# A change to a kernel

A Trainium2 kernel in raw Bass. Each change is traced through the code before it is run; then its result is given, and at the end why.

## The inputs

From the reference program:

~~~python
D_MODEL = 1024
BATCH = 1
SEQ = 256
DEPTH = 2
N_MEM = 256
EPS = 1e-6
A_WIDTH = 512
CONV_WIDTH = 3
POOL_WINDOWS = (2, 4, 8, 16)
POOL_GROUP = 128
B_WIDTH = 512
C_HEADS = 8
C_LATENT = 128
C_HEAD_DIM = 64
IDX_HEADS = 8
IDX_DIM = 64
DSA_TOPK_MAX = 256
Q_BLOCK = 128
REL_BUCKETS = 32
REL_MAX_DIST = 128
D_HEADS = 4
D_KEY = 128
D_VAL = 128
CHUNK = 64
X_HEADS = 4
X_HEAD_DIM = 256
N_KEYS = 128
N_EXPERTS = 16384
PEER_HEADS = 8
PEER_QDIM = 256
PEER_HALF = 128
PEER_TOPK = 16
PEER_BLOCK = 128
EVEN_SPLITS = (512, 512, 512, 512)
ODD_SPLITS = (1024, 128, 512, 64, 8, 512, 512, 512, 512)
EVEN_IN = 2048
ODD_IN = 3784
MIX_WIDTH = 1024
BLOCK = 128
MLA_HEADS = 8
MLA_Q_LORA = 256
MLA_KV_LORA = 128
MLA_NOPE = 64
MLA_ROPE = 32
MLA_V = 64
ROPE_BASE = 10000.0
DIL_HEADS = 8
DIL_HEAD_DIM = 64
DIL_PATTERNS = ((128, 1), (512, 4), (2048, 16))
SWA_Q_HEADS = 16
SWA_KV_HEADS = 2
SWA_HEAD_DIM = 64
SWA_WINDOW = 128
D_FF = -(-8 * D_MODEL // (3 * 256)) * 256
N_ODD = DEPTH // 2
def setup_inputs(seed=0):
    out = dict(first_inputs(seed))
    for name, value in second_inputs(seed + 1).items():
        if name != "x":
            out[name + "_2"] = value
    return out
def setup_inputs(seed=0):
    import zlib
    import numpy as np
    out = dict(_drawn_inputs(seed))
    spreads = {}
    factors = {'even_pool_scale': 2.901,
     'odd_kv_norm': 8.0,
     'odd_hg_norm': 6.684,
     'mem_norm': 5.988,
     'xattn_norm': 7.456,
     'peer_norm': 4.487,
     'e_q_norm_2': 7.498,
     'e_kv_norm_2': 4.002,
     'ffn_norm_2': 2.745,
     'o_sinks_2': 3.558}
    for name, (base, spread) in spreads.items():
        noise = np.random.default_rng([zlib.crc32(name.encode()), seed]).standard_normal(out[name].shape)
        drawn = base * np.exp(spread * noise) if base else spread * noise
        out[name] = __import__('jax').numpy.asarray(drawn.astype(out[name].dtype))
    for name, factor in factors.items():
        out[name] = (out[name] * factor).astype(out[name].dtype)
    return out
~~~

## The kernel

This version passes the check below. Parts that the changes do not touch are left out, as marked.

~~~python
from contextlib import ExitStack
import concourse.bass as bass
from concourse import mybir
import numpy as np
P = 128
T = 256
NT = T // P
D = 1024
DC = D // P
EPS = 1e-6
BLK = 1024
SLOTS = 2
NBUF = 4
BANKS = 4
ALL_BANKS = 8
# ... lines 16 to 18 left out
N_KEYS = 128
# ... lines 20 to 22 left out
D_FF = 2816
# ... lines 24 to 42 left out
NORMS = [("mix0", DC, "mix_norm", 0), ("mem", DC, "mem_norm", 0), ("x0", DC, "xattn_norm", 0),
# ... lines 44 to 47 left out
NORM_NO = {n[0]: i for i, n in enumerate(NORMS)}
ADDS = {"mix0": "even_out", "x0": "x0o", "peer0": None, "mix1": "odd_out", "x1": "x1o", "peer1": None,
        "mix2": "e_out", "ffn0": "ffn0d", "mix3": "o_out", "ffn1": "ffn1d"}
def attention_items(kind):
    heads = {"x0": 4, "x1": 4, "dsa": 8, "mla": 16, "swa": 16}[kind]
# ... lines 53 to 58 stand in the diff
        groups.append((key, reader))
    def lin(name, n, reader, per=1):
        for m in range(n):
# ... lines 62 to 97 left out
    def peer(l):
# ... lines 99 to 106 left out
                for f in range(2):
                    g((p + "s", tt, b, f), "act")
        if l == 0:
# ... lines 110 to 120 stand in the diff
        g(("even_in", m), "act")
        blocks.append((("even_in", m, 0), ("even_in", m)))
        if m == 7:
# ... lines 124 to 209 left out
def build_stacks(nc, x, mem, vecs, cst, w_stream, iw_w, sinks, rel_bias, c_cnt, c_neg, c_masks, c_bucket,
                 c_rope, c_dil, c_swa, out):
    groups, blocks = plan_groups()
    NO = {key: n for n, (key, _) in enumerate(groups)}
    BNO = {key: n for n, (key, _) in enumerate(blocks)}
    reader = ["dve" if r == "both" else r for _, r in groups]
    both_no = {key: n for n, key in enumerate(key for key, r in groups if r == "both")}
    assert len(NO) == len(groups) and len(BNO) == len(blocks)
    seen, rank = {"act": 0, "dve": 0}, []
    for r in reader:
        seen[r] += 1
# ... lines 221 to 228 stand in the diff
        turn = (turn + 1) % ALL_BANKS
    with ExitStack() as ctx:
        def sb(name, shape, dt=F32):
            return ctx.enter_context(nc.sbuf_tensor(name, shape, dt))
        def sem(name):
            return ctx.enter_context(nc.semaphore(name))
        def stage(*wanted):
            with ExitStack() as scope:
                held = [scope.enter_context(nc.sbuf_tensor(name, [P] + list(shape), dt)) for name, shape, dt in wanted]
                return [t[tuple([slice(None)] * (len(w[1]) + 1))] for t, w in zip(held, wanted)]
        AR = 32768 - DC * T
        h = stage(("h_before", [AR], F32), ("h", [DC, T], F32))[1]
        (gates,) = stage(("gates", [N_KEYS, T], F32))
# ... lines 242 to 278 left out
        hg_o = hg_A.rearrange("p (a b) -> p a b", a=4)
        ml_cq, ml_ckv, ml_kr, ml_qB, ml_kB, ml_vB, ml_nH, ml_nL, ml_q, ml_k, ml_vA, ml_rope, ml_t, ml_neg, \
            ml_dil, ml_nf = stage(
# ... lines 282 to 288 left out
                                          ("sw_bias", [32, 256], F32))
        ff_s, ff_f, ff_aH, ff_aL = stage(("ff_s", [2, 256], F32), ("ff_f", [2, 256], F32),
                                         ("ff_aH", [FC, 256], F32R), ("ff_aL", [FC, 256], F32R))
# ... lines 292 to 305 stand in the diff
        snk = sb("snk", [P, 16])
# ... lines 307 to 317 stand in the diff
        hn, memn, pr_q, wgt = (hnH, hnL), (memH, memL), (pr_qH, pr_qL), (wgtH, wgtL)
        ident, ones, iota = con[:, 0:128], con[:, 128:256], con[:, 256:384]
        def V(name, c):
            return vec[:, VOFF[name] + c:VOFF[name] + c + 1]
# ... lines 322 to 326 left out
        group_done = sem("group_done")
        read_by = {"act": sem("read_by_act"), "dve": sem("read_by_dve")}
        bank_high = sem("bank_high")
        slot_in = [sem(f"slot_in{i}") for i in range(SLOTS)]
        w_high, w_low = sem("w_high"), sem("w_low")
        v_done = sem("v_done")
        values, highs = sem("values"), sem("highs")
        sq_done, hn_done, h_ready = sem("sq_done"), sem("hn_done"), sem("h_ready")
        chain_v, chain_a = sem("chain_v"), sem("chain_a")
        x_in, mem_in, con_in, cst_in, cnt_in, odd_in_s, rb_in, ml_in, sw_in = [
            sem(n) for n in ("x_in", "mem_in", "tables_in", "small_weights_in", "cnt_in", "odd_consts_in", "relb_in", "mla_consts_in",
                             "swa_bias_in")]
        h_parked, h_back_in, kv_back_in = [sem(n) for n in ("h_parked", "h_back_in", "x1_kv_back_in")]
        kv_parked = [sem(f"x1_kv_parked{i}") for i in range(2)]
        zero_done, ev_y, pooled = sem("zero_done"), sem("ev_y"), sem("pooled")
# ... lines 342 to 347 stand in the diff
        ho_sq_s, silu_s, hg_y = sem("ho_squares"), sem("hg_silu"), sem("hg_y")
        ckv_sq_s, ckvn_s, rel_used = sem("ckv_sq"), sem("ckvn"), sem("rel_used")
        cq_sq_s, mla_n, mla_qk, ff_low = sem("cq_sq"), sem("mla_normed"), sem("mla_qk"), sem("ff_low")
        eps_set, sink_set = sem("eps_set"), sem("sink_set")
        out_done = sem("out_done")
        def freed_by(b):
# ... lines 354 to 375 stand in the diff
            return ring[:, b // 2 % SLOTS, b % 2 * BLK:(b % 2 + 1) * BLK]
        fed = {}
        def feed(eng, n):
            if id(eng) not in fed:
                return
            nxt, split, own = fed[id(eng)]
            while nxt < len(blocks) and (nxt < NBUF or last_read(nxt - NBUF) < n):
                if own(nxt):
                    split(eng, nxt)
                nxt += 1
            fed[id(eng)][0] = nxt
        def read_of(eng, key):
            n = NO[key]
            feed(eng, n)
            eng.wait_ge(read_by[reader[n]], rank[n])
# ... lines 391 to 395 left out
        for kind in ("x0", "dsa", "x1", "mla", "swa"):
# ... lines 397 to 413 left out
        def probs_done(eng, kind, j):
            if kind in ("x0", "x1"):
                read_of(eng, (kind, "S", j))
            else:
                feed(eng, NO[(kind, "S", j)])
# ... lines 419 to 425 stand in the diff
        block = ctx.enter_context(nc.Block())
        @block.sync
        def _(sp):
# ... lines 429 to 433 left out
            for p in range(SLOTS):
                sp.dma_start(ring[:, p, :], w_stream[p]).then_inc(slot_in[p], 16)
            with sp.Fori(1, npairs // SLOTS) as i:
                for slot in range(SLOTS):
                    sp.wait_ge(w_low, i * (2 * SLOTS) + (2 * slot + 2 - 2 * SLOTS))
                    sp.dma_start(ring[:, slot, :].unsqueeze(1), w_stream[bass.ds(i * SLOTS + slot, 1)].rearrange(
                        "a p n -> p a n")).then_inc(slot_in[slot], 16)
# ... lines 441 to 445 left out
        def _(pool):
            pool.dma_start(mem_raw, mem).then_inc(mem_in, 16)
            for dst, src in ((iww[:, :, :], iw_w), (snk[:, :], sinks),
# ... lines 449 to 455 stand in the diff
                pool.wait_ge(read_by["dve"], rank[NO[(f"x{l}o", DC - 1)]])
                pool.dma_start(h_dram[l], h).then_inc(h_parked, 16)
                fed[id(pool)] = [pools[l].start, split_low, lambda b: b in pools[l]]
                for m in range(8, 16):
                    feed(pool, NO[(f"peer{l}q", m)])
                if l == 0:
# ... lines 462 to 464 left out
                    for hh in range(2):
                        for tt in range(NT):
# ... lines 467 to 477 stand in the diff
            pool.dma_start(od_neg, c_neg).then_inc(odd_in_s, 16)
            pool.dma_start(hg_mask, c_masks).then_inc(odd_in_s, 16)
            pool.dma_start(hg_QL0.unsqueeze(1)[0:32, :, 0:512], c_bucket.unsqueeze(1)).then_inc(odd_in_s, 16)
# ... lines 481 to 491 left out
            for tt in range(NT):
                src = bass.AP(tensor=relb_dram.tensor, offset=T - 1 - tt * P, ap=[[8 * 512 - 1, P], [512, 8], [1, T]])
# ... lines 494 to 507 left out
        def _(pe):
            at = [0]
# ... lines 510 to 516 left out
            def reused(n):
                if before[n] is not None:
                    pe.wait_ge(read_by[reader[before[n]]], rank[before[n]])
# ... lines 520 to 525 left out
            def product(dst, left, right, start, stop):
                (lh, ll), (rh, rl) = left, right
                pe.matmul(dst, lh, rh, start=start, stop=False, skip_group_check=True)
                pe.matmul(dst, lh, rl, start=False, stop=False, skip_group_check=True)
                return pe.matmul(dst, ll, rh, start=False, stop=stop, skip_group_check=True)
            def both(pair, *ix):
                return pair[0][ix], pair[1][ix]
# ... lines 533 to 625 left out
            def peer(l):
                p = f"peer{l}"
                rms(p)
                for b in range(2):
                    lin(p + "q", range(8 * b, 8 * b + 8), hn, first=(lambda k: normed(p, k)) if b == 0 else None)
                    read_of(pe, (p + "q", 8 * b + 7))
                    for tt in range(NT):
                        for f in range(2):
                            ps = bank((p + "s", tt, b, f))
                            for j in range(4):
                                hp = 4 * f + j
                                last = product(ps[:, j * P:(j + 1) * P],
                                               both(pr_q, FULL, 8 * b + hp, slice(tt * P, (tt + 1) * P)),
                                               both(w((p + "key", b)), FULL, slice(hp * P, (hp + 1) * P)), True, True)
# ... lines 640 to 702 stand in the diff
                rms(f)
                for m in range(FC):
                    for s in range(2):
                        ps = bank((f + "gu", m, s))
                        blk = w((f + "gu", m, s))
# ... lines 708 to 712 left out
                        last.then_inc(group_done, 1)
# ... lines 714 to 815 left out
            for b in range(4):
                for e in range(2):
                    for s in range(2):
                        ps = bank(("uq", 2 * b + e, s))
                        blk = w(("uq", b))
# ... lines 821 to 856 left out
        def _(act):
            links, reads, splits = [0], [0], [0]
            fed[id(act)] = [0, split_high, lambda b: True]
            def link(ins):
                links[0] += 1
                ins.then_inc(chain_a, 1)
                act.wait_ge(chain_a, links[0])
            def take(key):
                assert reader[NO[key]] == "act" and rank[NO[key]] == reads[0] + 1, key
                reads[0] += 1
# ... lines 867 to 873 stand in the diff
                    read_of(act, key)
                else:
                    splits[0] += 1
                    act.wait_ge(values, splits[0])
                act.activation(dst, src, ACT.Copy).then_inc(highs, 1)
            def high_of(key, dst, scale=1.0, src=lambda ps: ps[:, 0:T]):
                ps = filled(act, key)
                act.activation(dst, src(ps), ACT.Copy, scale=scale).then_inc(bank_high, 1)
            def squares(name):
                i = NORM_NO[name]
                src = mem_raw if name == "mem" else h
# ... lines 885 to 905 left out
            def attention(kind):
# ... lines 907 to 937 left out
                for tt in range(NT):
                    for half in range(2):
                        high_of((kind, "OT", tt, half), att_OTH[:, half * 4:half * 4 + 4, tt * P:(tt + 1) * P],
                                src=lambda ps: ps[:, :].rearrange("p (a b) -> p a b", a=4))
# ... lines 942 to 955 left out
            def peer(l):
# ... lines 957 to 965 left out
                if l == 0:
# ... lines 967 to 970 left out
                    for hh in range(2):
                        for tt in range(NT):
# ... lines 973 to 1023 stand in the diff
                squares(f)
                for m in range(FC):
# ... lines 1026 to 1028 left out
                    act.activation(ff_s[:, m % 2, :], ps[:, 0:T], ACT.Silu).then_inc(read_by["act"], 1)
# ... lines 1030 to 1032 left out
            act.wait_ge(eps_set, 1)
# ... lines 1034 to 1037 left out
            for m in range(16):
                dst = ev_pv[:, m, 16:272] if m < 4 else (ev_u, ev_c, ev_b)[(m - 4) % 3][:, (m - 4) // 3, :]
# ... lines 1040 to 1132 left out
        def _(dve):
            links, reads, splits = [0], [0], [0]
            fed[id(dve)] = [0, split_low, lambda b: not any(b in r for r in pools)]
            def link(ins):
                links[0] += 1
                ins.then_inc(chain_v, 1)
                dve.wait_ge(chain_v, links[0])
            def take(key):
                assert reader[NO[key]] == "dve" and rank[NO[key]] == reads[0] + 1, key
                reads[0] += 1
# ... lines 1143 to 1149 stand in the diff
                return dve.tensor_tensor(dst, src, part.bitcast(F32), ALU.subtract)
            def low_of(key, dst, part, src=lambda ps: ps[:, 0:T]):
                ps = take(key)
                dve.wait_ge(bank_high, both_no[key] + 1)
                dve.tensor_tensor(dst, src(ps), part.bitcast(F32), ALU.subtract).then_inc(read_by["dve"], 1)
            def rms(name):
                _, _, gain, col = NORMS[NORM_NO[name]]
                src = mem_raw if name == "mem" else h
                dst = h if name == "final" else sq
                H, L = (memH, memL) if name == "mem" else hn
                whole = name in ("final", "final2")
# ... lines 1161 to 1167 stand in the diff
            def add(name):
                for m in range(DC):
                    ps = take((ADDS[name], m))
                    dve.tensor_tensor(h[:, m, :], h[:, m, :], ps[:, 0:T], ALU.add).then_inc(read_by["dve"], 1)
            def attention(kind):
# ... lines 1173 to 1213 left out
                for tt in range(NT):
                    for half in range(2):
                        place = (FULL, slice(half * 4, half * 4 + 4), slice(tt * P, (tt + 1) * P))
                        low_of((kind, "OT", tt, half), att_OTL[place], att_OTH[place],
                               src=lambda ps: ps[:, :].rearrange("p (a b) -> p a b", a=4))
            def peer(l):
# ... lines 1220 to 1272 left out
                for tt in range(NT):
                    dve.wait_ge(exps, NT * l + tt + 1)
                    link(dve.tensor_reduce(small[:, 32:40], pr_e[tt], AX.X, ALU.add))
                    link(dve.reciprocal(small[:, 40:48], small[:, 32:40]))
                    dve.tensor_tensor(pr_g[tt], pr_e[tt], spread(small[:, 40:48], 2, KTOP),
# ... lines 1278 to 1322 stand in the diff
                for c in range(DC):
                    dve.tensor_tensor(h[:, c, :], h_back[:, c, :], psacc[c // 2][:, (c % 2) * T:(c % 2 + 1) * T],
# ... lines 1325 to 1373 left out
            for j in range(4):
# ... lines 1375 to 1381 left out
                dve.tensor_tensor(ycat[:, j, :], ev_b[:, j, :], ev_z[:, j, :], ALU.mult).then_inc(values, 1)
            for j in range(4):
                low(ycatL[:, j, :], ycat[:, j, :], ycatH[:, j, :]).then_inc(ev_y, 1)
            for j in range(4):
                ps = take(("pool", j))
                dve.wait_ge(bank_high, both_no[("pool", j)] + 1)
                dve.scalar_tensor_tensor(ycatL[:, 4 + j, :], ps[:, 0:T], V("even_pool_scale", j),
                                         ycatH[:, 4 + j, :].bitcast(F32), ALU.mult,
                                         ALU.subtract).then_inc(read_by["dve"], 1)
            add("mix0")
            cross(0)
# ... lines 1393 to 1399 stand in the diff
                dve.tensor_scalar(od_iw[:, tt, :], ps[:, 0:8], 8 ** -0.5, None, ALU.mult).then_inc(read_by["dve"], 1)
            dve.wait_ge(odd_in_s, 48)
            dve.wait_ge(hg_sig, 1)
# ... lines 1403 to 1408 left out
            for tt in range(NT):
                for hd in range(8):
                    i = tt * 8 + hd
                    read_of(dve, ("is", tt, hd))
                    if hd == 0:
                        dve.tensor_scalar(od_sc[:, tt, :], od_rel[:, i % 2, :], od_iw[:, tt, 0:1], None,
                                          ALU.mult).then_inc(rel_used, 1)
# ... lines 1416 to 1461 left out
            dve.tensor_tensor(dk, A3[:, :, 0, P - 1:P].broadcast_to([P, 4, P]), A3[:, :, 0, :],
                              ALU.subtract).then_inc(hg_diff, 1)
# ... lines 1464 to 1469 left out
            dve.tensor_tensor(KX, dk, k3[:, :, 0, :], ALU.mult).then_inc(hg_prod, 1)
            keep_level(n - 1, LEVELS[-1])
            link(dve.tensor_scalar(od_sel, od_sc, -3.2e38, None, ALU.is_lt))
            link(dve.tensor_scalar(od_sel, od_sel, -1.0, -NEG, ALU.add, ALU.mult))
            link(dve.tensor_tensor(od_sel, od_sel, od_neg, ALU.add))
# ... lines 1475 to 1481 stand in the diff
            dve.wait_ge(rb_in, 32)
            attention("dsa")
# ... lines 1484 to 1493 left out
            dve.tensor_tensor(ml_t[r, 0, :], ml_kr[r, 0, :], ml_rope[r, 0, :], ALU.mult)
            link(dve.tensor_tensor(ml_t[r, 1, :], ml_kr[r, 1, :], ml_rope[r, 1, :], ALU.mult))
# ... lines 1496 to 1505 stand in the diff
            r = slice(0, 96)
            for hd in range(8):
                for s in range(2):
                    ps = take(("uq", hd, s))
                    dve.tensor_tensor(ml_t[r, s, :], ps[r, 0:T], ml_rope[r, s, :], ALU.mult).then_inc(read_by["dve"], 1)
                dve.wait_ge(read_by["dve"], reads[0])
# ... lines 1512 to 1524 left out
def _tables():
    f = np.float32
    tok = np.arange(T)
# ... lines 1528 to 1541 left out
    onehot = (np.arange(32)[:, None] == bucket[None, :]).astype(f)
# ... lines 1543 to 1578 left out
    groups, blocks = plan_groups()
    out = np.zeros((len(blocks), P, BLK), np.float32)
    for n, (key, _) in enumerate(blocks):
# ... lines 1582 to 1588 left out
        elif name in ("x0k", "x1k"):
            b = chunk(a["xattn_wkv"][int(name[1])], m)
        elif name in ("x0v", "x1v"):
            wv = a["xattn_wkv"][int(name[1])][:, D + m * 512:D + (m + 1) * 512]
            b = cut(wv[key[2] * 256:(key[2] + 1) * 256], slice(None))
        elif name in ("x0q", "x1q"):
            b = chunk(a["xattn_wq"][int(name[1])], m)
        elif name in ("x0o", "x1o"):
            b = chunk(a["xattn_wo"][int(name[1])], m)
        elif name in ("peer0q", "peer1q"):
            b = chunk(a["peer_wq"][int(name[4])], m)
        elif name in ("peer0key", "peer1key"):
            keys = a["peer_keys"][int(name[4])].reshape(16, P, P)[8 * m:8 * m + 8]
            b = keys.transpose(2, 0, 1).reshape(P, -1)
        elif name in ("peer0u", "peer1u"):
            u = a["peer_u"][int(name[4])][m * P:(m + 1) * P]
            b = u.reshape(P, DC, P).transpose(2, 1, 0).reshape(P, -1)
        elif name in ("peer0v", "peer1v"):
# ... lines 1607 to 1637 left out
        elif name in ("ffn0gu", "ffn1gu"):
            b = chunk(a["f_w_gate_up_2"][int(name[3])], key[2] * FC + m)
        elif name in ("ffn0d", "ffn1d"):
# ... lines 1641 to 1683 left out
~~~

## The check

Each version is built for the chip and then run in the instruction-level simulator with its race detector on. The run must end, and the outputs must be finite and agree with the reference within bounds. A version can fail by a data race, a semaphore race, a deadlock, NaN or inf, wrong values, a read of memory that it has not written, or a refusal by the build. The simulator fills memory that was never written with NaN and refuses most reads of bytes that still belong to an earlier tile.

## Change 1, to the kernel above

~~~diff
--- before.py
+++ after.py
@@ -53,6 +53,8 @@
     return [(h, tt) for h in range(heads) for tt in range(NT)]
 ATT_LAG_PT, ATT_LAG_O = 2, 5
 DEEP = 4
+AHEAD = 40
+POOLED = AHEAD + 3
 def plan_groups():
     groups, blocks = [], []
     def g(key, reader):
@@ -110,11 +112,9 @@
             keys_values(1)
         for tt in range(NT):
             g((p + "slotT", tt), "act")
-        for q in range(T // 4):
-            g((p + "G", q), "act")
         for n in range(N_KEYS):
-            g((p + "U", n), "act")
-            blocks.append(((p + "u", n), (p + "U", n)))
+            blocks.append(((p + "u", n), ("act", l, n)))
+        for n in range(N_KEYS):
             blocks.append(((p + "v", n), ("peer", l, n)))
     norm("mix0")
     for m in range(16):
@@ -221,8 +221,8 @@
         rank.append(seen[r])
     bank_of, before, holder, turn = [], [], {}, 0
     for n, (key, _) in enumerate(groups):
-        looped = key[0] in ("peer0G", "peer0U", "peer1G", "peer1U")
-        turn = key[1] % BANKS if looped else 0 if groups[n - 1][0][0] in ("peer0U", "peer1U") else turn
+        slots = ("peer0slotT", "peer1slotT")
+        turn = BANKS + key[1] if key[0] in slots else 0 if groups[n - 1][0][0] in slots else turn
         bank_of.append(turn)
         before.append(holder.get(turn))
         holder[turn] = n
@@ -292,14 +292,13 @@
         sb("arena", [P, 32768])
         (sq,) = stage(("sq", [DC, T], F32))
         (onehot,) = stage(("onehot", [16, P], F32))
-        gact, wf, wgtH, wgtL = stage(("gact", [2, T], F32), ("wf", [2, T], F32), ("wgtH", [2, T], F32R),
-                                     ("wgtL", [2, T], F32R))
+        act_in, wgtH, wgtL = stage(("act_in", [4, T], F32), ("wgtH", [2, T], F32R), ("wgtL", [2, T], F32R))
         sb("shared", [P, DC * T])
         hnH, hnL = sb("hnH", [P, DC, T], F32R), sb("hnL", [P, DC, T], F32R)
         ring = sb("ring", [P, SLOTS, 2 * BLK])
         wH, wL = sb("wH", [P, NBUF, BLK], F32R), sb("wL", [P, NBUF, BLK], F32R)
-        root_sb = sb("root", [P, T])
-        eps = sb("eps", [P, 1])
+        act_out = sb("act_out", [P, 2, T])
+        root_sb = act_out[:, 0, :]
         vec = sb("vec", [P, NVEC])
         con = sb("con", [P, NCST])
         iww = sb("iww", [P, DC, 8])
@@ -307,11 +306,13 @@
         rb = sb("rb", [32, 8])
         slotT = sb("slotT", [P, 3, T])
         small = sb("small", [P, 96])
+        eps = small[:, 80:81]
         lbv = sb("lbv", [P, 24])
         psum = [ctx.enter_context(nc.psum_tensor(f"bank{i}", [P, 512], F32)) for i in range(ALL_BANKS)]
         psacc = psum[BANKS:]
         relb_dram = nc.dram_tensor("relb_rows", [P, 8, 512], F32, kind="Internal").ap()
         h_dram = nc.dram_tensor("h_parked", [2, P, DC, T], F32, kind="Internal").ap()
+        act_dram = nc.dram_tensor("act_parked", [N_KEYS, P, T], F32, kind="Internal").ap()
         x1k_dram = nc.dram_tensor("x1k_parked", [P, 8, T], F32, kind="Internal").ap()
         x1v_dram = nc.dram_tensor("x1v_parked", [P, 2, 1024], F32, kind="Internal").ap()
         FULL = slice(None)
@@ -342,6 +343,9 @@
         att_logits, att_probs = sem("att_logits"), sem("att_probs")
         tops, exps, picks = sem("tops"), sem("exps"), sem("picks")
         onehots, weighted, wgt_high, wgt_low = [sem(n) for n in ("onehots", "weighted", "wgt_high", "wgt_low")]
+        u_done, u_read, g_done, g_read = [sem(n) for n in ("u_done", "u_read", "g_done", "g_read")]
+        act_parked = [sem(f"act_parked{i}") for i in range(2)]
+        act_back = [sem(f"act_back{i}") for i in range(4)]
         rows_out = sem("relb_rows_out")
         lb_max, lb_exp = sem("lb_max"), sem("lb_exp")
         hg_sig, hg_ln, hg_diff, hg_exp, hg_prod = [sem(n) for n in ("hg_sig", "hg_ln", "hg_diff", "hg_exp", "hg_prod")]
@@ -354,22 +358,25 @@
             return blocks[b][1]
         def last_read(b):
             key = freed_by(b)
-            return NO[(f"peer{key[1]}U", min(key[2] + 1, N_KEYS - 1))] if key[0] == "peer" else NO[key]
-        def split_high(eng, b, i=None):
-            eng.wait_ge(slot_in[b // 2 % SLOTS], 16 * (b // 4 + 1) if i is None else i * 32 + 16 * (b // 4 + 1))
+            if key[0] == "act":
+                return len(groups)
+            return NO[(f"peer{key[1]}slotT", NT - 1)] if key[0] == "peer" else NO[key]
+        def split_high(eng, b, i=0):
+            eng.wait_ge(slot_in[b // 2 % SLOTS], i * 16 + 16 * (b // 4 + 1))
             if b >= NBUF:
-                key = freed_by(b - NBUF if i is None else b - NBUF + 8)
-                back = 0 if i is None else i * 4 - 4
-                if key[0] == "peer":
-                    eng.wait_ge(v_done, back + (key[1] * N_KEYS + key[2] + 1))
+                key = freed_by(b - NBUF)
+                if key[0] == "act":
+                    eng.wait_ge(u_done, i * 4 + (key[1] * N_KEYS + key[2] + 1))
+                elif key[0] == "peer":
+                    eng.wait_ge(v_done, i * 4 + (key[1] * N_KEYS + key[2] + 1))
                 else:
-                    eng.wait_ge(group_done, back + (NO[key] + 1))
+                    eng.wait_ge(group_done, NO[key] + 1)
             eng.activation(wH[:, b % NBUF, :], raw(b), ACT.Copy).then_inc(w_high, 1)
-        pools = [range(BNO[(f"peer{l}q", 8, 0)], BNO[(f"peer{l}u", 0)] + NBUF) for l in range(2)]
-        def split_low(eng, b, i=None):
-            if i is None and any(b in (r.start, r.stop) for r in pools):
+        pools = [range(BNO[(f"peer{l}q", 8, 0)], BNO[(f"peer{l}u", 0)] + POOLED) for l in range(2)]
+        def split_low(eng, b, i=0):
+            if isinstance(i, int) and any(b in (r.start, r.stop) for r in pools):
                 eng.wait_ge(w_low, b)
-            eng.wait_ge(w_high, b + 1 if i is None else i * 8 + (b + 1))
+            eng.wait_ge(w_high, i * 4 + (b + 1))
             eng.tensor_tensor(wL[:, b % NBUF, :], raw(b), wH[:, b % NBUF, :].bitcast(F32),
                               ALU.subtract).then_inc(w_low, 1)
         def raw(b):
@@ -419,7 +426,7 @@
                 eng.wait_ge(att_probs, probs_base[kind] + j + 1)
         def added(eng, name, c=DC - 1):
             if name in ("peer0", "peer1"):
-                feed(eng, NO[(name + "U", N_KEYS - 1)] + 1)
+                feed(eng, NO[(name + "slotT", NT - 1)] + 1)
                 eng.wait_ge(h_ready, DC * int(name[4]) + c + 1)
             else:
                 read_of(eng, (ADDS[name], c))
@@ -449,7 +456,7 @@
                              (rb[:, :], rel_bias)):
                 pool.dma_start(dst, src).then_inc(cst_in, 16)
             pool.dma_start(ev_cnt, c_cnt).then_inc(cnt_in, 16)
-            pool.memset(eps[:, :], EPS).then_inc(eps_set, 1)
+            pool.memset(eps, EPS).then_inc(eps_set, 1)
             pool.memset(ev_pv[:, :, 0:16], 0.0).then_inc(zero_done, 1)
             pool.memset(ev_cu[:, :, 0:2], 0.0).then_inc(zero_done, 1)
             def park(l):
@@ -467,11 +474,14 @@
                             read_of(pool, ("x1v", hh, tt))
                             pool.dma_start(x1v_dram[:, tt, hh * 512:(hh + 1) * 512],
                                            x1_v[:, tt, :]).then_inc(kv_parked[tt], 16)
-                feed(pool, NO[(f"peer{l}U", 0)])
-                assert fed[id(pool)][0] == pools[l].stop
+                feed(pool, NO[(f"peer{l}slotT", 0)])
+                b0 = BNO[(f"peer{l}u", 0)]
+                assert fed[id(pool)][0] == b0 + NBUF
                 del fed[id(pool)]
+                for b in range(b0 + NBUF, pools[l].stop):
+                    split_low(pool, b)
                 pool.wait_ge(h_parked, 16 * (l + 1))
-                pool.wait_ge(weighted, l * N_KEYS + DC)
+                pool.wait_ge(wgt_low, l * N_KEYS + DC)
                 pool.dma_start(h_back, h_dram[l]).then_inc(h_back_in, 16)
             park(0)
             added(pool, "peer0")
@@ -640,63 +650,69 @@
                             last.then_inc(group_done, 1)
                 if l == 0:
                     keys_values(1)
+                n0, b0 = NO[(p + "slotT", 0)], BNO[(p + "u", 0)]
+                assert at[0] == n0
+                held = [max(n for n in range(n0) if bank_of[n] == b) for b in range(ALL_BANKS)]
+                def evacuated(b):
+                    pe.wait_ge(read_by[reader[held[b]]], rank[held[b]])
+                def acts(i, c):
+                    if isinstance(i, int) and 4 * i + c < BANKS:
+                        evacuated(c)
+                    else:
+                        pe.wait_ge(u_read, i * 4 + (l * N_KEYS + c + 1 - BANKS))
+                    pe.wait_ge(w_low, i * 4 + (b0 + c + 1))
+                    blk = both((wH, wL), FULL, (b0 + c) % NBUF)
+                    for k in range(DC):
+                        last = product(psum[c % BANKS][:, 0:T], both(blk, FULL, slice(k * P, (k + 1) * P)),
+                                       both(hn, FULL, k), k == 0, k == DC - 1)
+                    last.then_inc(u_done, 1)
+                def tokens(i, j):
+                    if not isinstance(i, int):
+                        pe.wait_ge(g_read, i * 4 + (l * T // 4 + j + 1 - BANKS))
+                    elif j >= NT:
+                        evacuated(BANKS + j)
+                    pe.wait_ge(onehots, i * 4 + (l * T // 4 + j + 1))
+                    for m in range(4):
+                        k = (4 * j + m) % 8
+                        last = pe.matmul(psacc[j][:, m * P:(m + 1) * P], onehot[:, k, :], onehot[:, 8 + k, :],
+                                         start=True, stop=True)
+                    last.then_inc(g_done, 1)
+                def outs(i, c):
+                    pe.wait_ge(wgt_low, i * 4 + (l * N_KEYS + c + 1))
+                    pe.wait_ge(w_low, i * 4 + (b0 + N_KEYS + c + 1))
+                    blk = both((wH, wL), FULL, (b0 + N_KEYS + c) % NBUF)
+                    for m in range(DC):
+                        last = product(psacc[m // 2][:, (m % 2) * T:(m % 2 + 1) * T],
+                                       both(blk, FULL, slice(m * P, (m + 1) * P)), both(wgt, FULL, c % 2),
+                                       isinstance(i, int) and (i, c) == (0, 0) and m % 2 == 0, False)
+                    last.then_inc(v_done, 1)
+                for j in range(4):
+                    acts(0, j)
+                with pe.Fori(1, AHEAD // 4) as i:
+                    for j in range(4):
+                        acts(i, j)
                 for tt in range(NT):
                     ps = bank((p + "slotT", tt))
                     pe.wait_ge(picks, NT * l + tt + 1)
                     for k, src in enumerate((pr_g[tt], pr_i1[tt], pr_i2[tt])):
                         last = pe.transpose(ps[:, k * P:(k + 1) * P], src.rearrange("p a b -> p (a b)"), ident)
                     last.then_inc(group_done, 1)
-                n0 = NO[(p + "G", 0)]
-                assert at[0] == n0
-                def tokens(i):
-                    for b in range(BANKS):
-                        n = n0 + b
-                        if isinstance(i, int):
-                            reused(n)
-                        else:
-                            pe.wait_ge(read_by["act"], i * BANKS + (rank[n0] + b - BANKS))
-                        pe.wait_ge(onehots, i * BANKS + (l * T // 4 + b + 1))
-                        for j in range(4):
-                            k = (4 * b + j) % 8
-                            last = pe.matmul(psum[bank_of[n]][:, j * P:(j + 1) * P], onehot[:, k, :],
-                                             onehot[:, 8 + k, :], start=True, stop=True)
-                        last.then_inc(group_done, 1)
-                tokens(0)
+                for j in range(4):
+                    acts(0, AHEAD + j)
+                    tokens(0, j)
                 with pe.Fori(1, T // 16) as i:
-                    tokens(i)
-                at[0] += T // 4
-                u0, b0 = NO[(p + "U", 0)], BNO[(p + "u", 0)]
-                def first(i, j):
-                    n = u0 + j
-                    if isinstance(i, int):
-                        reused(n)
-                    else:
-                        pe.wait_ge(read_by["act"], i * 4 + (rank[u0] + j - BANKS))
-                    pe.wait_ge(w_low, i * 8 + (b0 + 2 * j + 1))
-                    blk = both((wH, wL), FULL, (b0 + 2 * j) % NBUF)
-                    for k in range(DC):
-                        last = product(psum[bank_of[n]][:, 0:T], both(blk, FULL, slice(k * P, (k + 1) * P)),
-                                       both(hn, FULL, k), k == 0, k == DC - 1)
-                    last.then_inc(group_done, 1)
-                def second(i, j):
-                    pe.wait_ge(wgt_low, i * 4 + (l * N_KEYS + j + 1))
-                    pe.wait_ge(w_low, i * 8 + (b0 + 2 * j + 2))
-                    blk = both((wH, wL), FULL, (b0 + 2 * j + 1) % NBUF)
-                    for c in range(DC):
-                        last = product(psacc[c // 2][:, (c % 2) * T:(c % 2 + 1) * T],
-                                       both(blk, FULL, slice(c * P, (c + 1) * P)), both(wgt, FULL, j % 2),
-                                       isinstance(i, int) and (i, j) == (0, 0) and c % 2 == 0, False)
-                    last.then_inc(v_done, 1)
-                first(0, 0)
-                for j in range(1, 4):
-                    first(0, j)
-                    second(0, j - 1)
+                    for j in range(4):
+                        acts(i, AHEAD + j)
+                        tokens(i, j)
+                with pe.Fori(0, (N_KEYS - AHEAD - T // 4) // 4) as i:
+                    for j in range(4):
+                        acts(i, AHEAD + T // 4 + j)
+                pe.wait_ge(g_read, (l + 1) * T // 4)
+                for j in range(4):
+                    outs(0, j)
                 with pe.Fori(1, N_KEYS // 4) as i:
                     for j in range(4):
-                        first(i, j)
-                        second(i, j - 1)
-                second(N_KEYS // 4 - 1, 3)
-                at[0] += N_KEYS
+                        outs(i, j)
                 stands[0] = b0 + 2 * N_KEYS
             def ffn(l):
                 f = f"ffn{l}"
@@ -867,7 +883,7 @@
                 return filled(act, key)
             def root(key, n):
                 ps = take(key)
-                act.activation(root_sb[:, :], ps[:, 0:T], ACT.Sqrt, bias=eps[:, :],
+                act.activation(root_sb, ps[:, 0:T], ACT.Sqrt, bias=eps,
                                scale=1.0 / n).then_inc(read_by["act"], 1)
             def high(dst, src, key=None):
                 if key:
@@ -973,51 +989,71 @@
                             if hh:
                                 act.wait_ge(kv_parked[tt], 16 * 5)
                             copy(("x1v", hh, tt), x1_v[:, tt, :], cols=512)
+                feed(act, NO[(p + "slotT", 0)])
+                b0 = BNO[(p + "u", 0)]
+                assert fed[id(act)][0] == b0 + NBUF
+                def acted(i, c):
+                    act.wait_ge(u_done, i * 4 + (l * N_KEYS + c + 1))
+                    if l or not isinstance(i, int) or 4 * i + c >= 2:
+                        act.wait_ge(act_parked[c % 2], i * 32 + 16 * (l * N_KEYS // 2 + c // 2))
+                    act.activation(act_out[:, c % 2, :], psum[c % BANKS][:, 0:T],
+                                   ACT.Gelu_apprx_tanh).then_inc(u_read, 1)
+                    split_high(act, b0 + NBUF + c, i)
+                    act.wait_ge(u_read, i * 4 + (l * N_KEYS + c + 1))
+                    act.dma_start(act_dram[bass.ds(i * 4 + c, 1)].rearrange("a p t -> p a t"),
+                                  act_out[:, c % 2, :].unsqueeze(1)).then_inc(act_parked[c % 2], 16)
+                def gated(i, j):
+                    act.wait_ge(g_done, i * 4 + (l * T // 4 + j + 1))
+                    act.activation(gates[:, :, bass.ds(i * 16 + 4 * j, 4)],
+                                   psacc[j][:, :].rearrange("p (t n) -> p n t", t=4), ACT.Copy).then_inc(g_read, 1)
+                def acts_back(i, c):
+                    act.wait_ge(act_parked[c % 2], i * 32 + 16 * (l * N_KEYS // 2 + c // 2 + 1))
+                    act.dma_start(act_in[:, c % 4, :].unsqueeze(1), act_dram[bass.ds(i * 4 + c, 1)].rearrange(
+                        "a p t -> p a t")).then_inc(act_back[c % 4], 16)
+                def weights_high(i, c):
+                    act.wait_ge(weighted, i * 4 + (l * N_KEYS + c + 1))
+                    if not isinstance(i, int) or 4 * i + c >= 2:
+                        act.wait_ge(v_done, i * 4 + (l * N_KEYS + c - 1))
+                    act.activation(wgtH[:, c % 2, :].unsqueeze(1), gates[:, bass.ds(i * 4 + c, 1), :],
+                                   ACT.Copy).then_inc(wgt_high, 1)
+                with act.Fori(0, AHEAD // 4 - 1) as i:
+                    for j in range(4):
+                        acted(i, j)
                 for tt in range(NT):
                     act.wait_ge(tops, NT * l + tt + 1)
                     act.activation(pr_e[tt], pr_e[tt], ACT.Exp).then_inc(exps, 1)
+                for j in range(4):
+                    acted(0, AHEAD - 4 + j)
                 for tt in range(NT):
                     ps = take((p + "slotT", tt))
                     act.activation(slotT[:, :, tt * P:(tt + 1) * P], ps[:, 0:3 * P].rearrange("p (a b) -> p a b", a=3),
                                    ACT.Copy).then_inc(read_by["act"], 1)
-                n0 = NO[(p + "G", 0)]
                 act.wait_ge(h_parked, 16 * (l + 1))
                 for buf in kv_parked:
                     act.wait_ge(buf, 16 * 6)
                 with act.Fori(0, T // 16) as i:
-                    for b in range(BANKS):
-                        act.wait_ge(group_done, i * BANKS + (n0 + b + 1))
-                        act.activation(gates[:, :, bass.ds(i * 16 + 4 * b, 4)],
-                                       psum[bank_of[n0 + b]][:, :].rearrange("p (t n) -> p n t", t=4),
-                                       ACT.Copy).then_inc(read_by["act"], 1)
-                reads[0] += T // 4
-                u0, b0 = NO[(p + "U", 0)], BNO[(p + "u", 0)]
-                feed(act, u0)
-                assert fed[id(act)][0] == b0 + 4
-                def row(i, j, v, u):
-                    at = i * 4
-                    act.wait_ge(group_done, at + (u0 + j + 1))
-                    if not isinstance(i, int) or at + j >= 2:
-                        act.wait_ge(weighted, at + (l * N_KEYS + j - 1))
-                    act.activation(gact[:, j % 2, :], psum[bank_of[u0 + j]][:, 0:T],
-                                   ACT.Gelu_apprx_tanh).then_inc(read_by["act"], 1)
-                    act.wait_ge(weighted, at + (l * N_KEYS + j + 1))
-                    if not isinstance(i, int) or at + j >= 2:
-                        act.wait_ge(v_done, at + (l * N_KEYS + j - 1))
-                    act.activation(wgtH[:, j % 2, :], wf[:, j % 2, :], ACT.Copy).then_inc(wgt_high, 1)
-                    for b, wanted in ((b0 + 2 * j + 3, v), (b0 + 2 * j + 4, u)):
-                        if wanted and isinstance(i, int):
-                            split_high(act, b + 8 * i)
-                        elif wanted:
-                            split_high(act, b, i)
+                    for j in range(4):
+                        acted(i, AHEAD + j)
+                        gated(i, j)
                 for j in range(4):
-                    row(0, j, j >= 1, True)
+                    acts_back(0, j)
+                with act.Fori(0, (N_KEYS - AHEAD - T // 4) // 4) as i:
+                    for j in range(4):
+                        acted(i, AHEAD + T // 4 + j)
+                for j in range(4):
+                    weights_high(0, j)
+                    acts_back(1, j)
+                    if j:
+                        split_high(act, b0 + N_KEYS + 3 + j)
                 with act.Fori(1, N_KEYS // 4 - 1) as i:
                     for j in range(4):
-                        row(i, j, True, True)
+                        weights_high(i, j)
+                        acts_back(i, 4 + j)
+                        split_high(act, b0 + N_KEYS + 3 + j, i)
                 for j in range(4):
-                    row(N_KEYS // 4 - 1, j, j < 3, j < 2)
-                reads[0] += N_KEYS
+                    weights_high(N_KEYS // 4 - 1, j)
+                    if not j:
+                        split_high(act, b0 + 2 * N_KEYS - 1)
                 fed[id(act)][0] = b0 + 2 * N_KEYS
             def ffn(l):
                 f = f"ffn{l}"
@@ -1143,7 +1179,7 @@
                 return filled(dve, key)
             def root(key):
                 read_of(dve, key)
-                link(dve.reciprocal(root_sb[:, :], root_sb[:, :]))
+                link(dve.reciprocal(root_sb, root_sb))
             def low(dst, src, part):
                 splits[0] += 1
                 dve.wait_ge(highs, splits[0])
@@ -1161,7 +1197,7 @@
                 root(("norm", name))
                 for c in range(DC + 1):
                     if c < DC:
-                        dve.scalar_tensor_tensor(dst[:, c, :], src[:, c, :], V(gain, col + c), root_sb[:, :],
+                        dve.scalar_tensor_tensor(dst[:, c, :], src[:, c, :], V(gain, col + c), root_sb,
                                                  ALU.mult, ALU.mult).then_inc(hn_done if whole else values, 1)
                     if c and not whole:
                         low(L[:, c - 1, :], sq[:, c - 1, :], H[:, c - 1, :]).then_inc(hn_done, 1)
@@ -1278,45 +1314,52 @@
                                       ALU.mult).then_inc(picks, 1)
                     dve.wait_ge(picks, NT * l + tt + 1)
                 read_of(dve, (p + "slotT", 1))
-                n0 = NO[(p + "G", 0)]
-                def rows(i):
-                    for b in range(4):
-                        if not isinstance(i, int) or b >= 2:
-                            dve.wait_ge(group_done, i * 4 + (n0 + b - 1))
-                        for j in range(4):
-                            k = (4 * b + j) % 8
-                            tok = i * 16 + (4 * b + j)
-                            dve.tensor_scalar(onehot[:, k, :], iota, slotT[:, 2, bass.ds(tok, 1)], None, ALU.is_equal)
-                            last = dve.tensor_scalar(onehot[:, 8 + k, :], iota, slotT[:, 1, bass.ds(tok, 1)],
-                                                     slotT[:, 0, bass.ds(tok, 1)], ALU.is_equal, ALU.mult)
-                        last.then_inc(onehots, 1)
-                rows(0)
+                b0 = BNO[(p + "u", 0)]
+                def rows(i, j):
+                    if not isinstance(i, int) or j >= 2:
+                        dve.wait_ge(g_done, i * 4 + (l * T // 4 + j - 1))
+                    for m in range(4):
+                        k = (4 * j + m) % 8
+                        tok = i * 16 + (4 * j + m)
+                        dve.tensor_scalar(onehot[:, k, :], iota, slotT[:, 2, bass.ds(tok, 1)], None, ALU.is_equal)
+                        last = dve.tensor_scalar(onehot[:, 8 + k, :], iota, slotT[:, 1, bass.ds(tok, 1)],
+                                                 slotT[:, 0, bass.ds(tok, 1)], ALU.is_equal, ALU.mult)
+                    last.then_inc(onehots, 1)
+                def weigh(i, c):
+                    dve.wait_ge(act_back[c % 4], i * 16 + 16 * (l * N_KEYS // 4 + c // 4 + 1))
+                    row = gates[:, bass.ds(i * 4 + c, 1), :]
+                    dve.tensor_tensor(row, act_in[:, c % 4, :].unsqueeze(1), row, ALU.mult).then_inc(weighted, 1)
+                def weights_low(i, c):
+                    dve.wait_ge(wgt_high, i * 4 + (l * N_KEYS + c + 1))
+                    dve.tensor_tensor(wgtL[:, c % 2, :].unsqueeze(1), gates[:, bass.ds(i * 4 + c, 1), :],
+                                      wgtH[:, c % 2, :].bitcast(F32).unsqueeze(1), ALU.subtract).then_inc(wgt_low, 1)
+                for j in range(4):
+                    rows(0, j)
+                    split_low(dve, b0 + POOLED + j)
                 with dve.Fori(1, T // 16) as i:
-                    rows(i)
-                u0, b0 = NO[(p + "U", 0)], BNO[(p + "u", 0)]
-                feed(dve, u0)
-                assert fed[id(dve)][0] == b0 + 4
-                def row(i, j, v, u):
-                    dve.wait_ge(read_by["act"], i * 4 + (rank[u0] + j))
-                    row_no = i * 4 + j
-                    dve.tensor_tensor(wf[:, j % 2, :].unsqueeze(1), gact[:, j % 2, :].unsqueeze(1),
-                                      gates[:, bass.ds(row_no, 1), :], ALU.mult).then_inc(weighted, 1)
-                    dve.wait_ge(wgt_high, i * 4 + (l * N_KEYS + j + 1))
-                    dve.tensor_tensor(wgtL[:, j % 2, :], wf[:, j % 2, :], wgtH[:, j % 2, :].bitcast(F32),
-                                      ALU.subtract).then_inc(wgt_low, 1)
-                    for b, wanted in ((b0 + 2 * j + 3, v), (b0 + 2 * j + 4, u)):
-                        if wanted and isinstance(i, int):
-                            split_low(dve, b + 8 * i)
-                        elif wanted:
-                            split_low(dve, b, i)
-                dve.wait_ge(w_low, b0 + NBUF)
+                    for j in range(4):
+                        rows(i, j)
+                        split_low(dve, b0 + POOLED + j, i)
+                with dve.Fori(0, (N_KEYS - AHEAD - T // 4) // 4) as i:
+                    for j in range(4):
+                        split_low(dve, b0 + POOLED + T // 4 + j, i)
+                dve.wait_ge(g_read, (l + 1) * T // 4)
+                weigh(0, 0)
                 for j in range(4):
-                    row(0, j, j >= 1, True)
+                    weigh(0, j + 1)
+                    weights_low(0, j)
+                    split_low(dve, b0 + N_KEYS + 3 + j)
                 with dve.Fori(1, N_KEYS // 4 - 1) as i:
                     for j in range(4):
-                        row(i, j, True, True)
+                        weigh(i, j + 1)
+                        weights_low(i, j)
+                        split_low(dve, b0 + N_KEYS + 3 + j, i)
                 for j in range(4):
-                    row(N_KEYS // 4 - 1, j, j < 3, j < 2)
+                    if j < 3:
+                        weigh(N_KEYS // 4 - 1, j + 1)
+                    weights_low(N_KEYS // 4 - 1, j)
+                    if not j:
+                        split_low(dve, b0 + 2 * N_KEYS - 1)
                 fed[id(dve)][0] = b0 + 2 * N_KEYS
                 dve.wait_ge(v_done, (l + 1) * N_KEYS)
                 dve.wait_ge(h_back_in, 16 * (l + 1))
@@ -1393,7 +1436,7 @@
             peer(0)
             rms("mix1")
             root(("ckv_sq",))
-            dve.scalar_tensor_tensor(od_ckvn, od_ckv, V("odd_kv_norm", 0), root_sb[:, :], ALU.mult,
+            dve.scalar_tensor_tensor(od_ckvn, od_ckv, V("odd_kv_norm", 0), root_sb, ALU.mult,
                                      ALU.mult).then_inc(ckvn_s, 1)
             for tt in range(NT):
                 ps = take(("iw", tt))
@@ -1475,7 +1518,7 @@
             dve.wait_ge(silu_s, 1)
             for hd in range(4):
                 root(("ho_sq", hd))
-                link(dve.scalar_tensor_tensor(hg_o[:, hd, :], hg_o[:, hd, :], V("odd_hg_norm", hd), root_sb[:, :],
+                link(dve.scalar_tensor_tensor(hg_o[:, hd, :], hg_o[:, hd, :], V("odd_hg_norm", hd), root_sb,
                                               ALU.mult, ALU.mult))
                 dve.tensor_tensor(hg_o[:, hd, :], hg_o[:, hd, :], od_hg[:, hd, :], ALU.mult).then_inc(values, 1)
                 low(od_yL[:, 4 + hd, :], hg_o[:, hd, :], od_yH[:, 4 + hd, :]).then_inc(hg_y, 1)
@@ -1496,10 +1539,10 @@
             link(dve.tensor_tensor(ml_k[r, :, :], spread(ml_t[r, 0, :], 1, 8), spread(ml_t[r, 1, :], 1, 8), ALU.add))
             root(("cq_sq",))
             for c in range(2):
-                dve.scalar_tensor_tensor(ml_nf[:, c, :], ml_cq[:, c, :], V("e_q_norm_2", c), root_sb[:, :],
+                dve.scalar_tensor_tensor(ml_nf[:, c, :], ml_cq[:, c, :], V("e_q_norm_2", c), root_sb,
                                          ALU.mult, ALU.mult).then_inc(values, 1)
             root(("ckv2_sq",))
-            dve.scalar_tensor_tensor(ml_nf[:, 2, :], ml_ckv, V("e_kv_norm_2", 0), root_sb[:, :], ALU.mult,
+            dve.scalar_tensor_tensor(ml_nf[:, 2, :], ml_ckv, V("e_kv_norm_2", 0), root_sb, ALU.mult,
                                      ALU.mult).then_inc(values, 1)
             for c in range(3):
                 low(ml_nL[:, c, :], ml_nf[:, c, :], ml_nH[:, c, :]).then_inc(mla_n, 1)
~~~

### Trace

**Step 1. Hunks, in order.**
- Constants `AHEAD = 40`, `POOLED = 43`.
- `plan_groups`: `G` and `U` groups removed. All 128 `u` blocks come first, with key `("act", l, n)`, then 128 `v` blocks with key `("peer", l, n)`.
- Bank turn: slotT goes to banks 4 and 5, then the turn returns to 0.
- Buffers: `gact` and `wf` give way to `act_in` [4, T]; `act_out` [2, T] is new and `root_sb` is its row 0; `eps` becomes `small[:, 80:81]`; `act_dram` is new.
- Semaphores `u_done`, `u_read`, `g_done`, `g_read`, `act_parked` x2, `act_back` x4.
- `last_read`, `split_high`, `pools`, `split_low`: new offsets, 4 blocks per trip.
- `added` and `park`: the pool engine splits up to block b0+42, and reloads `h_back` after `wgt_low`.
- PE: `acts`, `tokens`, `outs`. Act: `acted`, `gated`, `acts_back`, `weights_high`. DVE: `rows`, `weigh`, `weights_low`.
- Small edits of `root_sb` and `eps` operands.

**Step 2. Do the asserts on `fed` hold?** `last_read` of an act block is `len(groups)`, so `feed` cannot pass `nxt - NBUF = b0`; it stops at b0+4. Blocks b0..b0+3 follow ordinary freeing keys. Both asserts expect b0+NBUF, which matches. `fed` is later set to b0+256, and the v blocks' `last_read` is slotT, already behind. Consistent.

**Step 3. Low splits counted.** The pool engine does b0+4..b0+42. DVE starts at b0+43 with 4 blocks, then 15 trips of 4, then 6 trips of 4: 88 blocks, ending at b0+130. Then b0+131..134, then trips 1..30 give b0+135..254, then b0+255. None is missed or doubled. At b0+43, `b in (r.start, r.stop)` holds, so DVE waits `w_low >= b0+43`, which orders the two engines' increments.

**Step 4. PE's first phase.** `acts(0, 0..3)`, then trips 1..9 (36), then 4, then trips 1..15 (60), then 6 trips (24): 4+36+4+60+24 = 128 increments of `u_done` per layer. Banks 0..3 are released by `evacuated(c)` for c < 4 and by `u_read >= c-3` afterwards. PE needs lows up to b0+39 before slotT, and the pool engine supplies up to b0+42 without DVE. Act runs `acted` 0..35, the two exps, `acted` 36..39, then `take` of slotT. No cycle there.

**Step 5. `act_out` and its DMA.** For c = 2, `acted` waits `act_parked[0] >= 16`, the store of c = 0. At the first trip of the initial loop, c = 0 gives a wait of 0 for l = 0, which is harmless. The store waits `u_read >= c+1`, the completion of the activation before it. One store per parity is in flight, so 16 per store is unambiguous. After the phase, `acts_back` up to c = 127 waits for both final stores, so the later write of `root_sb` is ordered after the DMA reads.

**Step 6. Reading back.** `acts_back(1, j)` writes `act_in[j]` for row 4+j. Before it, `weights_high(0, j)` waits `weighted >= j+1`, so DVE has finished with row j. `weigh` waits `act_back[c % 4] >= 16*(c//4+1)` for l = 0. The DRAM read waits on the matching `act_parked` count, the completion semaphore that the Trainium skill's "DMA: Bandwidth & Descriptors" asks for. Ordered.

**Step 7. `gates` and the accumulator banks.** DVE and PE both wait `g_read >= (l+1)*64` before `weigh` and `outs`. Act's copy of psacc is complete then, so PE does not overlap it in a bank. `weights_high` at c = 2 waits `v_done >= 1`, freeing `wgtH[0]`; `wgtL[0]` follows through `wgt_high`.

**Step 8. High splits in the u phase.** `split_high(act, b0 + NBUF + c, i)` frees through block b0+c, an act key, so the wait is `u_done >= 4i + 128l + c + 1`. In the last loop, c = 104+j and i = 5, j = 3 gives base block b0+107 and a wait of 128 for l = 0. It splits b0+131, which is v3. All of these are reachable.

**Step 9. High splits in the v phase, unrolled part.** For j = 1, 2, 3 the blocks are b0+132..134 (v4..v6). `freed_by` gives b0+128..130, keys `("peer", l, 0..2)`, hence `v_done >= 1, 2, 3`. PE reaches these, since the blocks v0..v3 are already split.

**Step 10. High splits in the v phase, looped part.** The call is `split_high(act, b0 + N_KEYS + 3 + j, i)` in `act.Fori(1, N_KEYS // 4 - 1)`. Does the key picked at build time stand for the block of the trip? At j = 0 the argument is b = b0+131. `key = freed_by(b - NBUF)` no longer adds i's offset, so it looks up block b0+127. That is the last u block, with key `("act", l, 127)`.

The branch taken is `eng.wait_ge(u_done, i * 4 + (key[1] * N_KEYS + key[2] + 1))`. At l = 0, i = 1 this is 4 + 0 + 127 + 1 = 132. The block actually being replaced, at b0+135 (v7), is v3, which would be counted by `v_done`, not `u_done`.

**Step 11. Can `u_done` reach 132?** Step 4 gives exactly 128 for layer 0. Only `acts` increments it, and the next `acts` belongs to `peer(1)`, which PE enters after all of layer 0's `outs`. For j = 1..3 the lookup is b0+128..130, the peer branch, so only j = 0 is wrong, and it comes first in the trip.

**Step 12. Who is stuck.** Act reaches the call: `weights_high(1, 0)` needs `weighted >= 5` and `v_done >= 3`, both attainable with v0..v6 split. It then stops at `u_done >= 132`. `w_high` stays at b0+135, so DVE's `split_low` for v7 waits `w_high >= b0+136`. Act cannot issue the next `weights_high`, so `wgt_high` stays at 5 and PE's `outs` stops for lack of `wgt_low` after row 4. PE never gets to layer 1. The cycle is Act → PE → Act.

**Step 13. Remaining places.** `small` has 96 columns and column 80 is in range; other uses of `small` are partly left out. The pool engine's `h_back` load waits `wgt_low >= 8`, which is also not met, since `wgt_low` stops at 5. SP stalls as `w_low` stops. These are consequences.

**Step 14. Weighing.** No earlier race or refusal showed in the printed lines. The wait of 132 against a maximum of 128 holds on every schedule, in layer 0, at the first trip of Act's v loop. The forecast is a deadlock.

Verdict before the run: it deadlocks (chance of passing: 3 in 100).

### Result

The version deadlocked.

~~~text
DeadlockException: Deadlock detected!
simulate(): machine quiescent with 7 timeline(s) still parked — deadlock:
  Core 0: DVE waits for ACT, ACT waits for PE, PE waits for DVE.
  The program has branches, so an instruction said to be still to come may never run.
  Core 0: DVE is stuck at I-17722 (TensorTensor, kernel.py:380): w_high (Sem106) is 226 and must be >= 227. ACT I-13562 (Activation, kernel.py:374) would add 1, but ACT is stuck at it; 293 more instructions would add to it.
  Core 0: ACT is stuck at I-13562 (Activation, kernel.py:374): u_done (Sem142) is 128 and must be >= 132. PE I-6212 (Matmult, kernel.py:540) would add 1, but comes 2305 instructions after I-3633, where PE is stuck; 19 more instructions would add to it.
  Core 0: PE is stuck at I-3633 (RegisterAlu, just before kernel.py:538): wgt_low (Sem141) is 5 and must be >= 6. DVE I-17712 (TensorTensor, kernel.py:1334) adds 1 on each pass of its loop, and DVE is stuck in that loop at I-17722; 19 more instructions would add to it.
  Core 0: SP is stuck at I-21210 (FusedRegOps, just before kernel.py:446): w_low (Sem107) is 226 and must be >= 228. PL I-294 (TensorTensor, kernel.py:380) would add 1, but comes 18 instructions after I-268, where PL is stuck; 329 more instructions would add to it.
  Core 0: PL is stuck at I-268 (DMACopy, kernel.py:485): wgt_low (Sem141) is 5 and must be >= 8. DVE I-17712 (TensorTensor, kernel.py:1334) adds 1 on each pass of its loop, and DVE is stuck in that loop at I-17722; 19 more instructions would add to it.
~~~

## Trying a fix

Step 10 found it: ACT's `u_done >= 132` against 128 comes from the j = 0 call, whose key lookup uses block b0+127 for every trip. The repair must look up a v block and count `v_done`; starting the loop at 0 with constants raised by 4 does so.

~~~diff
--- before.py
+++ after.py
@@ -1046,9 +1046,9 @@
                     if j:
                         split_high(act, b0 + N_KEYS + 3 + j)
-                with act.Fori(1, N_KEYS // 4 - 1) as i:
+                with act.Fori(0, N_KEYS // 4 - 2) as i:
                     for j in range(4):
-                        weights_high(i, j)
-                        acts_back(i, 4 + j)
-                        split_high(act, b0 + N_KEYS + 3 + j, i)
+                        weights_high(i, 4 + j)
+                        acts_back(i, 8 + j)
+                        split_high(act, b0 + N_KEYS + 7 + j, i)
                 for j in range(4):
                     weights_high(N_KEYS // 4 - 1, j)
~~~

The base blocks become b0+135..138, so `freed_by` gives v3..v6 and the waits are `v_done >= 4i + 128l + 4 + j`, which `outs` supplies. The 30 trips still cover rows 4..123, loads 8..127 and blocks to b0+254; `slot_in` and `act_parked` counts are unchanged. The risk is a fault hidden behind the stop, in the `h_back` reload over `gates` or in layer 1. The printed waits there look ordered. Chance of passing: 85 in 100.

The patched version passed the check.

The patched version passed, which bears out the forecast; it was not run on a chip. The patch cures the fault: from trip 0 each lookup lands on a v block, and the wait counts the product that frees the buffer. It gives up nothing of the change, since the rows, loads and splits and their order stay the same. No other printed place needs mending: the looped splits of the u phase all look up u blocks. The line that places `h_back` is left out, so the forecast's words on its reload over `gates` rest on a line that is not shown.

## Why change 1 failed

`split_high` picks its semaphore while the program is built, and the loop register moves only the count. The block looked up must therefore have the same kind of key as the block whose buffer is reused in every trip. The rule comes from the code's arithmetic. Before the change, u and v blocks alternated and each trip advanced 8 blocks, so the kind was the same in every trip. A chip would hang too (not run): the Trainium skill's "Debugging Trainium Hangs" names unsatisfiable semaphore waits as a cause.

The trace in hindsight. The verdict was right, by the right cause. Step 10 decided it, with step 11's count of 128. Step 12 is false in "The cycle is Act → PE → Act": PE waits for `wgt_low`, which only DVE increments, and DVE is held at `w_high`, so the cycle runs PE, DVE, Act, PE, as the message says. Step 10's "no longer adds i's offset" is also inexact: the earlier lookup added a fixed 8 blocks, the offset of trip 1, and never i's own. The pass of the patched version shows that the check found no second fault behind the stall, and that the orderings of steps 5 to 7 and the move of `eps` into `small` in step 13 hold under the check.

To carry over. When a helper picks a semaphore at build time from a block index and adds the loop register only to the count, check that the block it looks up and the block it stands for in every trip have the same kind of key, first where the block order changes kind.
